# A change to a kernel

A Trainium2 kernel in Tile. Each change is traced through the code before it is run; then its result is given, and at the end why.

## The inputs

From the reference program:

~~~python
D_MODEL = 1024
BATCH = 1
SEQ = 256
DEPTH = 2
GRID_W = 64
EPS = 1e-6
Q_BLOCK = 128
ROPE_THETA = 10000.0
NEG_INF = -1e30
N_GROUPS = 4
GROUP_WIDTH = D_MODEL // N_GROUPS
MIX_WIDTH = N_GROUPS * GROUP_WIDTH
D_FF = 256 * ((8 * D_MODEL // 3 + 255) // 256)
NA_HEAD_DIM = 64
NA_HEADS = GROUP_WIDTH // NA_HEAD_DIM
NA_KH = 8
NA_KW = 16
MLA_HEADS = 4
MLA_V = GROUP_WIDTH // MLA_HEADS
MLA_NOPE = 64
MLA_ROPE = 32
MLA_Q_RANK = D_MODEL // 4
MLA_KV_RANK = D_MODEL // 8
DIFF_HEADS = 4
DIFF_V = GROUP_WIDTH // DIFF_HEADS
DIFF_QK = DIFF_V // 2
GQA_HEADS = 4
GQA_KV_HEADS = 2
GQA_DIM = GROUP_WIDTH // GQA_HEADS
T5_BUCKETS = 32
T5_MAX_DIST = 128
A_IN = 3 * NA_HEADS * NA_HEAD_DIM
B_IN = MLA_Q_RANK + MLA_KV_RANK + MLA_ROPE
C_IN = 3 * DIFF_HEADS * DIFF_V
D_IN = (GQA_HEADS + 2 * GQA_KV_HEADS) * GQA_DIM
IN_WIDTH = A_IN + B_IN + C_IN + D_IN
IN_SPLITS = [A_IN, A_IN + B_IN, A_IN + B_IN + C_IN]
DEPTH_2 = 1
HEAD_DIM = 64
RMS_EPS = 1e-6
NEG_INF_2 = -1e30
MOBA_TOPK = 3
def setup_inputs(seed=0):
    out = dict(first_inputs(seed))
    for name, value in second_inputs(seed + 1).items():
        if name != "x":
            out[name + "_2"] = value
    return out
def setup_inputs(seed=0):
    import zlib
    import numpy as np
    out = dict(_drawn_inputs(seed))
    spreads = {}
    factors = {'na_q_norm': 3.113,
     'na_k_norm': 3.04,
     'mla_q_lat_norm': 3.051,
     'mla_q_norm': 3.572,
     'mla_k_norm': 2.885,
     'diff_q_norm': 4.296,
     'diff_k_norm': 3.743,
     'gqa_q_norm': 3.563,
     'gqa_k_norm': 2.885,
     'ffn2_norm': 2.677,
     'pool_scale_2': 2.994,
     'sink_logits_2': 27.181}
    for name, (base, spread) in spreads.items():
        noise = np.random.default_rng([zlib.crc32(name.encode()), seed]).standard_normal(out[name].shape)
        drawn = base * np.exp(spread * noise) if base else spread * noise
        out[name] = __import__('jax').numpy.asarray(drawn.astype(out[name].dtype))
    for name, factor in factors.items():
        out[name] = (out[name] * factor).astype(out[name].dtype)
    return out
~~~

## The kernel

This version passes the check below. Parts that the changes do not touch are left out, as marked.

~~~python
import math
from contextlib import ExitStack
import numpy as np
import concourse.bass as bass
import concourse.tile as tile
from concourse import mybir
from concourse._compat import with_exitstack
F = mybir.dt.float32
R = mybir.dt.float32r
ACTF = mybir.ActivationFunctionType
ALU = mybir.AluOpType
AX = mybir.AxisListType
S = 256
D = 1024
# ... lines 15 to 49 left out
class Clock:
# ... lines 51 to 76 left out
    def ring(self, tag, bufs, ap):
        r = self.rings.setdefault(tag, [])
        r.append(ap.tensor.name)
        if len(r) > bufs:
            old = r[-1 - bufs]
            t = max((e[2] for b in (self.writes, self.reads) for e in b.pop(old, ())),
                    default=0.0)
            self._note(self.reads, ap, t, "dma")
# ... lines 85 to 98 left out
class Engine:
    def __init__(self, eng, name, clock, tc):
        self._eng, self._clock, self.name, self._tc = eng, clock, name, tc
    def __getattr__(self, op):
        f = getattr(self._eng, op)
        def call(*args, **kw):
# ... lines 105 to 110 left out
            sb = all(v.space != bass.MemoryType.PSUM for v in aps)
            if self.name == "act":
                cost = 55 + 0.84 * n + sum(93 for k in ("scale", "bias", "accum_out")
                                           if not isinstance(kw.get(k, 1.0), float))
            elif self.name == "dve":
# ... lines 116 to 125 left out
class Weights:
    UNIT = 1024
    def __init__(self, nc, act, dve, clock, stage, whi, wlo):
        self.nc, self.act, self.dve, self.clock = nc, act, dve, clock
# ... lines 130 to 133 left out
    def add(self, ap, k, n, per, cols=None):
        v = ap.rearrange("(k p) n -> p k n", p=128)
        if cols is not None:
# ... lines 137 to 139 left out
        for m in per if isinstance(per, list) else [per] * (k // per):
            assert m * n <= self.UNIT
            self.units.append((v[:, k0:k0 + m, :], m, n))
            k0 += m
        assert k0 == k
    def load(self):
        if self.units:
            src, per, n = self.units.pop(0)
            t = self.stage.tile([128, self.UNIT], F, tag="st", name="st")[:, :per * n]
            self.nc.sync.dma_start(out=t.rearrange("p (k n) -> p k n", n=n), in_=src)
            i = len(self.here) - N_STAGE
            at = max(self.here[-1:] + [self.cut_at[i] + 2000 if i >= 0 else 0.0]) + 1400
            self.here.append(at)
            self.clock.wrote(t, at)
            self.staged.append((t, n))
    def cut(self):
        if not self.staged:
            self.load()
        if self.staged:
            w, cols = self.staged.pop(0)
            m = w.shape[1]
            hi = self.whi.tile([128, self.UNIT], R, tag="hi", name="hi")[:, :m]
            lo = self.wlo.tile([128, self.UNIT], R, tag="lo", name="lo")[:, :m]
            self.clock.ring("hi", N_SPLIT, hi)
            self.clock.ring("lo", N_SPLIT, lo)
            self.act.activation(out=hi, in_=w, func=ACTF.Copy)
            n = len(self.cut_at)
            self.dve.tensor_tensor(out=lo, in0=w, in1=hi, op=ALU.subtract)
            self.cut_at.append(self.clock.t["dve"])
            self.ready.append(tuple(z.rearrange("p (k n) -> p k n", n=cols)
# ... lines 170 to 175 left out
    def get(self):
# ... lines 177 to 179 left out
        return (self.got - 1,) + self.ready.pop(0)
    def end(self, w):
        self.ended.add(w[0])
@with_exitstack
def decoder(ctx, tc, a, out):
    nc = tc.nc
    clock = Clock()
    act, dve, gps = (Engine(e, n, clock, tc) for e, n in (
        (nc.scalar, "act"), (nc.vector, "dve"), (nc.gpsimd, "pool")))
    PSUM = bass.MemoryType.PSUM
# ... lines 190 to 196 stand in the diff
    xt_p = pool("xt", 1)
    big = pool("big", 1)
    ws = Weights(nc, act, dve, clock, pool("stage", N_STAGE), whi_p, wlo_p)
    keep = pool("keep", 1)
    gain_p = pool("gain", 1)
    xg_p = pool("xg", 2)
    junk_p = pool("junk", 1)
    stat = pool("stat", 3)
    b1 = ctx.enter_context(ExitStack())
    wk = pool("wk", 2, b1)
# ... lines 207 to 233 left out
    for nm, n in IN2_ORDER:
        ws.add(a["w_in_2"], 8, n, 1024 // n, (IN2[nm], IN2[nm] + n))
    for c in range(0, 3 * D, 512):
        ws.add(a["w_in_2"], 8, 512, 2, (IN2["g"] + c, IN2["g"] + c + 512))
    for br in "cba":
        ws.add(a[f"w_proj_{br}_2"], 4, D, 1)
    ws.add(a["w_out_2"], 8, D, 1)
    x = keep.tile([128, 2, D], F, name="x")
# ... lines 242 to 247 stand in the diff
        return ap.rearrange("p (h d) -> p h d", d=d)
    def tok(t):
        return slice(t * 128, (t + 1) * 128)
    def half(h):
        return slice(h * 512, (h + 1) * 512)
    def psM():
        ps = mm_p.tile([128, 512], F, tag="mm", name="mmps")
        clock.ring("mm", 4, ps)
        return ps
    def psT():
# ... lines 258 to 266 stand in the diff
        nc.sync.dma_start(out=g, in_=ap.partition_broadcast(128))
        return g
    def mm(ps, lhsT, rhs, start, stop):
        clock.op("pe", _free(rhs) / 2.4 * (4 if rhs.dtype == F else 1) + 3, [ps], [lhsT, rhs])
        nc.tensor.matmul(ps, lhsT=lhsT, rhs=rhs, start=start, stop=stop)
    def T(ps, src):
        clock.op("pe", 110, [ps], [src])
        nc.tensor.transpose(ps, src, ident)
    def acc(pss, xh, xl, w, j, first, last):
        _, wh, wl = w
        for ps, c0, n in pss:
            mm(ps, xh, wh[:, j, c0:c0 + n], first, False)
            mm(ps, xh, wl[:, j, c0:c0 + n], False, False)
        for ps, c0, n in pss:
            mm(ps, xl, wh[:, j, c0:c0 + n], False, last)
    def rpow(ss, n, inv, tag):
        m = stat.tile([128, n], F, tag=f"m{tag}{n}", name="ms")
        dve.tensor_scalar(m, ss, inv, EPS, op0=ALU.mult, op1=ALU.add)
        r = stat.tile([128, n], F, tag=f"r{tag}{n}", name="r")
# ... lines 286 to 288 left out
        I = mybir.dt.int32
        dve.tensor_scalar(r.bitcast(I), m.bitcast(I), -0.5, float(0x5f3759df), op0=ALU.mult,
                          op1=ALU.add)
        q = stat.tile([128, 16], F, tag="q", name="q", bufs=1)[:, :n]
        for _ in range(3):
            dve.scalar_tensor_tensor(out=q, in0=m, scalar=-0.5, in1=r, op0=ALU.mult,
                                     op1=ALU.mult)
            dve.tensor_tensor(out=q, in0=q, in1=r, op=ALU.mult)
            dve.scalar_tensor_tensor(out=r, in0=q, scalar=1.5, in1=r, op0=ALU.add, op1=ALU.mult)
        return r
    def square_sum(src, tag):
        junk = junk_p.tile([128, D], mybir.dt.bfloat16, tag="junk", name="junk")
        ss = stat.tile([128, 1], F, tag="ss" + tag, name="ss")
        act.activation(out=junk[:, :src.shape[1]], in_=src, func=ACTF.Square, accum_out=ss)
        return ss
    def copy(i, out, in_):
        if i % 2:
            dve.tensor_copy(out, in_)
        else:
            act.activation(out=out, in_=in_, func=ACTF.Copy)
    def scaled(out, ps, s):
        act.activation(out=out, in_=ps, func=ACTF.Copy, scale=s)
    def less(lo, ps, s, hi):
        dve.scalar_tensor_tensor(out=lo, in0=ps, scalar=s, in1=hi.bitcast(F), op0=ALU.mult,
                                 op1=ALU.subtract)
    def split_out(hi, lo, ps, scale=None):
        if scale is None:
            act.activation(out=hi, in_=ps, func=ACTF.Copy)
            dve.tensor_tensor(out=lo, in0=ps, in1=hi, op=ALU.subtract)
        else:
            scaled(hi, ps, scale)
            less(lo, ps, scale, hi)
    def trans_split(hi, lo, src, scale=None):
        ps = psT()
        m = src.shape[1] // 128
        for j in range(m):
            T(ps[:, tok(j)], src[:, tok(j)])
        if scale is None or scale.shape[1] == 1:
            split_out(hi, lo, v3(ps[:, :128 * m], 128), scale)
        else:
            for j in range(m):
                scaled(hi[:, j], ps[:, tok(j)], scale[:, j:j + 1])
            for j in range(m):
                less(lo[:, j], ps[:, tok(j)], scale[:, j:j + 1], hi[:, j])
    bg = []
    def spawn(gen, first=False, at=None):
        at = clock.last if at is None else at
        bg.insert(0 if first else len(bg), [gen, at, at])
    def timed(f, *args):
        before, clock.last = clock.last, 0.0
        f(*args)
        end = clock.last
        clock.last = max(before, end)
        return end
    def resume(e):
        clock.last = e[2]
# ... lines 345 to 363 left out
        for _ in range(n):
# ... lines 365 to 368 left out
    def drain_until(cond):
        while not cond():
            if not run_ready():
                e = min((e for e in bg if not callable(e[1])), key=lambda e: e[1])
                clock.wait_pe(e[1])
# ... lines 374 to 377 left out
    class Norm:
# ... lines 379 to 390 left out
        def finish(self, t):
            r = rpow(square_sum(x[:, t, :], f"x{t}"), 1, 1.0 / D, f"x{t}")
            if self.final is not None:
                for h in range(2):
                    sl = x[:, t, half(h)]
                    dve.scalar_tensor_tensor(out=sl, in0=sl, scalar=r,
                                             in1=self.final[:, half(h)],
                                             op0=ALU.mult, op1=ALU.mult)
                r2 = rpow(square_sum(x[:, t, :], "f"), 1, 1.0 / D, "f")
                dve.tensor_tensor(out=r, in0=r, in1=r2, op=ALU.mult)
            rstd[t] = r
    def proj(K, n, per, evac, skew=False):
        ps = [psM() for _ in range(2)]
        per = per if isinstance(per, list) else [per] * (K // per)
        block = len(per) if skew else 1
        k0 = 0
        for u0 in range(0, len(per), block):
            w = [get() for _ in range(block)]
# ... lines 409 to 424 left out
    def wide(order, hi, lo, blocks, evac, before=None):
        nk = len(order)
        pss = [[psM() for _ in range(2)] for _ in range(2)]
        i0 = 0
        for b in blocks:
            w = [get() for _ in range(b)]
            last = i0 + b == nk
            for t in range(2):
                for hs in ((0,), (1,)) if last else ((0, 1),):
                    for i in range(i0, i0 + b):
# ... lines 435 to 437 left out
                        acc([(pss[t][h], h * 512, 512) for h in hs], hi[:, k, tok(t)],
                            lo[:, k, tok(t)], w[i - i0], 0, i == 0, i == nk - 1)
                        if t == 1 and hs[-1] == 1:
                            ws.end(w[i - i0])
                        if i < nk - 1:
                            tick()
                    if last:
                        evac(t, hs[0], pss[t][hs[0]])
            i0 += b
    def ffn(norm_out, first=None):
        hTh = big.tile([128, KF, S], R, tag="bigA", name="hTh")
        hTl = big.tile([128, KF, S], R, tag="bigB", name="hTl")
        for c in range(6):
            n = min(512, DFF - 512 * c)
            g = {}
            def ev_gate(t, ps):
                g[t] = wk.tile([128, 512], F, tag=f"fg{t}", name="fg", bufs=1)
                act.activation(out=g[t][:, :n], in_=ps[:, :n], func=ACTF.Silu, scale=rstd[t])
            def ev_up(t, ps):
                h = wk.tile([128, 512], F, tag=f"fh{t}", name="fh", bufs=1)
                dve.scalar_tensor_tensor(out=h[:, :n], in0=ps[:, :n], scalar=rstd[t],
                                         in1=g[t][:, :n], op0=ALU.mult, op1=ALU.mult)
                ks = slice(4 * c, 4 * c + n // 128)
                spawn(step(trans_split, hTh[:, ks, tok(t)], hTl[:, ks, tok(t)], h[:, :n]), True)
            proj(8, n, first if first and c == 0 else 1024 // n, ev_gate, skew=c == 0)
            proj(8, n, 1024 // n, ev_up)
# ... lines 464 to 560 stand in the diff
        att["busy"] = True
        while i4 < n:
            now = clock.pe
            nxt = [now + 300]
            if i4 < i3:
                nxt.append(y_at[i4])
            if i3 < i2:
                nxt.append(p_at[i3])
            if i2 < i1:
# ... lines 570 to 577 stand in the diff
            elif i3 < i2 and p_at[i3] <= now and i3 == i4 and have_v():
                y_at[i3] = timed(values, i3)
# ... lines 580 to 593 stand in the diff
                    scored()
                yield 0
            else:
                yield max(now + 100, min(nxt))
    def mixers(l, cols, rows, nlam, norm_out):
        yT = big.tile([128, 2, 11, S], R, tag="bigA", name="yT")
        yTh, yTl = yT[:, 0], yT[:, 1]
        scratch = big.tile([128, KF * S], F, tag="bigB", name="scratch")
        bias = scratch[:, 0:4096].rearrange("p (t h k) -> p t h k", t=2, h=8)
# ... lines 603 to 606 left out
        for i, src in enumerate((a["t5b"], a["nab"][l])):
            for t in range(2):
                nc.sync.dma_start(out=bias[:, t, 4 * i:4 * i + 4, :],
                                  in_=src[:, tok(t), :].rearrange("h q k -> q h k"))
# ... lines 611 to 615 left out
        def square(src):
            sq = scratch[:, 4864:4864 + _free(src)]
            if len(src.shape) == 3:
                sq = heads(sq, src.shape[2])
            act.activation(out=sq, in_=src, func=ACTF.Square)
            return sq
        def head_rstd(u, h, d, tag):
            ss = stat.tile([128, h], F, tag=f"hss{h}", name="hss")
            dve.reduce_sum(out=ss, in_=heads(square(u), d), axis=AX.X)
            return rpow(ss, h, 1.0 / d, tag)
        def by_head(out, in_, r, h, d):
            dve.tensor_tensor(out=out, in0=in_, in1=r[:, :h, None].to_broadcast([128, h, d]),
                              op=ALU.mult)
        def new_y():
            return wk.tile([128, 2, 256], F, tag="y", name="y")
        def new_yn(t):
            return wk.tile([128, 256], F, tag="yn", name="yn", bufs=1)
        def new_v(nh):
            return wk.tile([128, 2, nh, 64], F, tag="v", name="v", bufs=3)
        def new_qk(i):
            if i % 2 == 0:
                return tuple(v3(xg_p.tile([128, D], F, tag="xg", name="qkT"), 256)
                             for _ in range(2))
            return tuple(wk.tile([128, 4, 256], F, tag=n, name=n, bufs=1) for n in ("qT", "kT"))
        def post_rms(y, beta, k0):
            def post(t):
# ... lines 642 to 646 left out
                dve.scalar_tensor_tensor(out=yn, in0=y[:, t, :], scalar=r, in1=row(beta),
                                         op0=ALU.mult, op1=ALU.mult)
# ... lines 649 to 652 left out
            return post
        def ev_u(u):
            return lambda t, ps: scaled(u[:, t, :], ps, rstd[t])
        def ev_v(v):
            return lambda t, ps: scaled(v[:, t, :, 0:64], heads(ps[:, :256]), rstd[t])
        def pair(z, j):
            return z[:, j].bitcast(R), z[:, j + 2].bitcast(R)
        def qk_transposed(u, new, colq, colk, scale, hd, free=None):
            qcol = stat.tile([128, 1], F, tag="qcol", name="qcol")
            dve.scalar_tensor_tensor(out=qcol, in0=col(colq), scalar=scale, in1=col(colk),
                                     op0=ALU.mult, op1=ALU.mult)
            nh = 512 // hd
            rs = []
            for t in range(2):
                rs.append(head_rstd(u[:, t, :], nh, hd, "h"))
                yield 0
            yield
            for t in range(2):
                uh = heads(u[:, t, :], hd)
                by_head(uh, uh, rs[t], nh, hd)
# ... lines 673 to 676 left out
            qT, kT = new()
# ... lines 678 to 689 left out
        def latent(um, w):
# ... lines 691 to 702 left out
            rq, rk, ssr, cg, qs, ks, rs, kds = ({} for _ in range(8))
            for t in range(2):
# ... lines 705 to 708 left out
                cg[t] = wk.tile([128, 384], F, tag="pr", name="cg")
                dve.tensor_tensor(out=cg[t], in0=u[:, :384], in1=row("lat"), op=ALU.mult)
# ... lines 711 to 718 left out
            for t in range(2):
# ... lines 720 to 723 left out
                q = qs[t] = heads(wk.tile([128, 512], F, tag=f"fh{t}", name="qe",
                                          bufs=1)[:, :384], 96)
                scaled(q, heads(ps[:, :384], 96), rq[t])
# ... lines 727 to 729 left out
                kv = heads(ps, 128)
                k = ks[t] = heads(wk.tile([128, 384], F, tag="pr", name="ke"), 96)
# ... lines 732 to 737 left out
            for t in range(2):
                u = um[t]
                ss = stat.tile([128, 8], F, tag="hss8", name="hss")
                dve.reduce_sum(out=ss[:, 0:4], in_=square(qs[t]), axis=AX.X)
                dve.reduce_sum(out=ss[:, 4:8], in_=square(ks[t][:, :, 0:64]), axis=AX.X)
                dve.tensor_scalar(ss[:, 4:8], ss[:, 4:8], ssr[t], None, op0=ALU.add)
                kr = stat.tile([128, 32], F, tag="kr", name="kr", bufs=2)
                kd = kds[t] = stat.tile([128, 32], F, tag="kd", name="kd", bufs=2)
                for o in (0, 16):
                    dve.tensor_tensor(out=kd[:, o:o + 16], in0=u[:, 400 - o:416 - o],
                                      in1=mB[:, t, 1, o:o + 16], op=ALU.mult)
                dve.tensor_tensor(out=kr, in0=u[:, 384:416], in1=mA[:, t, 1], op=ALU.mult)
                dve.tensor_tensor(out=kd, in0=kd, in1=kr, op=ALU.add)
                rs[t] = rpow(ss, 8, 1.0 / 96, "hm")
# ... lines 752 to 754 left out
            for t in range(2):
                q, k, r = qs[t], ks[t], rs[t]
                by_head(q, q, r, 4, 96)
                by_head(k[:, :, 0:64], k[:, :, 0:64], r[:, 4:8], 4, 64)
                by_head(k[:, :, 64:96], kds[t][:, None, :].to_broadcast([128, 4, 32]),
                        r[:, 4:8], 4, 32)
                qr = q[:, :, 64:96]
                tm = heads(scratch[:, 5376 + 128 * t:5504 + 128 * t], 32)
                for o in (0, 16):
                    dve.tensor_tensor(
                        out=tm[:, :, o:o + 16], in0=qr[:, :, 16 - o:32 - o],
                        in1=mB[:, t, 0, o:o + 16][:, None, :].to_broadcast([128, 4, 16]),
                        op=ALU.mult)
                dve.tensor_tensor(out=qr, in0=qr,
                                  in1=mA[:, t, 0][:, None, :].to_broadcast([128, 4, 32]),
                                  op=ALU.mult)
# ... lines 771 to 773 left out
            qT, kT = new_qk(1)
            for t in range(2):
                for src, dst in ((qs[t], qT), (ks[t], kT)):
                    ps = v3(psT(), 128)
                    for h in range(4):
                        T(ps[:96, h, :], src[:, h, :])
                    if dst is qT:
                        scaled(dst[:96, :, tok(t)], ps[:96], qcol[:96])
                    else:
                        copy(t, dst[:96, :, tok(t)], ps[:96])
                    yield 0
# ... lines 785 to 797 stand in the diff
            qT, kT = yield from qk_transposed(u, lambda: new_qk(0), "diff_q", "diff_k",
                                              32 ** -0.5, 32)
            gcol = stat.tile([128, 1], F, tag="gcol", name="gcol")
            dve.tensor_scalar(gcol, col("subln"), 1.0 - lambda_init(l), None, op0=ALU.mult)
            def post(t):
                r = head_rstd(y[:, t, :], 4, 64, "hy")
                yield
                yield lambda: "yn" not in held
                held.add("yn")
                yn = new_yn(t)
                by_head(heads(yn), heads(y[:, t, :]), r, 4, 64)
                yield
                trans_split(yTh[:, 4:6, tok(t)], yTl[:, 4:6, tok(t)], yn, gcol)
                held.discard("yn")
# ... lines 812 to 825 stand in the diff
            qT, kT = yield from qk_transposed(u, lambda: new_qk(0), "na_q", "na_k",
                                              64 ** -0.5, 64, lambda: "diff_s" in finished)
            yield lambda: (4, 1) in finished
# ... lines 829 to 841 stand in the diff
            u = [w[:, 0:384] for w in ug]
            v = [heads(w[:, 384:512]) for w in ug]
            g = row("gqa")
            for t in range(2):
                for z, s in ((0, 0.125), (1, 1.0)):
                    for tab, c0, g0 in ((gA, 64, 128 * z), (gB, 128, 128 * z + 64)):
                        dve.scalar_tensor_tensor(
                            out=tab[:, t, z], in0=cst[:, t, c0:c0 + 64], scalar=s,
                            in1=g[:, g0:g0 + 64], op0=ALU.mult, op1=ALU.mult)
            rs, prs = [], []
            for t in range(2):
                rs.append(head_rstd(u[t], 6, 64, "h"))
                yield 0
            yield
            for t in range(2):
                u6 = heads(u[t])
                by_head(u6, u6, rs[t], 6, 64)
                pr = heads(wk.tile([128, 384], F, tag="gpr", name="pr"))
                tm = heads(wk.tile([128, 384], F, tag="prt", name="prt", bufs=1))
                for z, (h0, h1) in enumerate(((0, 4), (4, 6))):
                    n = h1 - h0
                    us, ts = (w[:, h0:h1, :].rearrange("p h (c e i) -> p h c e i", c=2, e=2)
                              for w in (u6, tm))
                    bs = gB[:, t, z].rearrange("p (c e i) -> p c e i", c=2, e=2)
                    for e in range(2):
                        for c in range(2):
                            dve.tensor_tensor(
                                out=ts[:, :, c, e, :], in0=us[:, :, c, 1 - e, :],
                                in1=bs[:, c, e, :][:, None, :].to_broadcast([128, n, 16]),
                                op=ALU.mult)
                    dve.tensor_tensor(
                        out=u6[:, h0:h1, :], in0=u6[:, h0:h1, :],
                        in1=gA[:, t, z][:, None, :].to_broadcast([128, n, 64]), op=ALU.mult)
                sh = "p (s hp) d -> p s hp d"
                dve.tensor_tensor(
                    out=pr[:, 0:4, :].rearrange("p (hp s) d -> p s hp d", s=2),
# ... lines 878 to 881 left out
                prs.append(pr)
                yield 0
            yield lambda: "mla_s" in finished
            qT, kT = new_qk(1)
            for t in range(2):
                pr = prs[t]
                ps = psT()
                for j in range(3):
                    T(ps[:, tok(j)], pr[:, 2 * j:2 * j + 2, :].rearrange("p h d -> p (h d)"))
                p3 = v3(ps, 128)
                split_out(qT[:, 0:2, tok(t)].bitcast(R), qT[:, 2:4, tok(t)].bitcast(R), p3[:, 0:2])
                split_out(kT[:, 0, tok(t)].bitcast(R), kT[:, 2, tok(t)].bitcast(R), p3[:, 2])
                yield 0
            yield
            yield lambda: (2, 1) in finished
# ... lines 897 to 910 stand in the diff
        spawn(differential(ud, vd), at=proj(8, 512, 2, ev_u(ud), skew=True))
        um = [wk.tile([128, 512], F, tag=f"fg{t}", name="um", bufs=1)[:, :416] for t in range(2)]
        w = []
        spawn(latent(um, w),
              at=proj(8, 416, 2, lambda t, ps: scaled(um[t], ps[:, :416], rstd[t])))
        proj(8, 256, 4, ev_v(vd))
        finished.add("diff_v")
        w += [get(), get()]
        un = wk.tile([128, 2, 512], F, tag="u", name="u")
        vn = new_v(4)
        spawn(neighbourhood(un, vn), at=proj(8, 512, 2, ev_u(un)))
# ... lines 922 to 924 left out
        def ev_gqa(t, ps):
            if not ug:
                drain_until(lambda: "mla_um" in finished)
                ug.extend(wk.tile([128, 512], F, tag=f"fg{i}", name="ug", bufs=1)
                          for i in range(2))
            scaled(ug[t], ps, rstd[t])
        at = proj(8, 512, 2, ev_gqa)
        spawn(grouped(ug), at=at)
# ... lines 933 to 945 left out
    warm = psT()
    for _ in range(WARM):
        mm(warm[:, 0:128], zero, zero, True, True)
# ... lines 949 to 951 left out
    spawn(step(nrm.half, 1, 0), at=0)
    spawn(step(nrm.half, 1, 1), at=0)
    spawn(step(nrm.finish, 0), at=0)
    spawn(step(nrm.finish, 1), at=0)
    for l in range(L):
        ffn(Norm(gains[:, 3 * l + 1]), FIRST if l == 0 else None)
        if l == 0:
            nc.sync.dma_start(out=cst, in_=a["cst"].rearrange("(t p) c -> p t c", p=128))
            for n in (3, 6):
                dve.tensor_tensor(out=gains[:, n], in0=gains[:, n], in1=gains[:, 7 + n // 6],
                                  op=ALU.mult)
        rows = sc.tile([128, NROWS], F, tag="rows", name="rows")
        nc.sync.dma_start(out=rows, in_=a["rows"][l].partition_broadcast(128))
        cols = stat.tile([128, NCOLS], F, tag="cols", name="cols", bufs=2)
# ... lines 966 to 968 left out
        lp = stat.tile([128, 2, 32], F, tag="lp", name="lp", bufs=1)
        dve.tensor_tensor(out=lp, in0=lr[:, :, 0, :], in1=lr[:, :, 1, :], op=ALU.mult)
        ls = stat.tile([128, 2], F, tag="ls", name="ls", bufs=1)
        dve.reduce_sum(out=ls, in_=lp, axis=AX.X)
        act.activation(out=ls, in_=ls, func=ACTF.Exp)
        nlam = stat.tile([128, 1], F, tag="nlam", name="nlam", bufs=2)
        dve.tensor_tensor(out=nlam, in0=ls[:, 1:2], in1=ls[:, 0:1], op=ALU.subtract)
        dve.tensor_scalar(nlam, nlam, -lambda_init(l), None, op0=ALU.add)
        mixers(l, cols, rows, nlam, Norm(gains[:, 3 * l + 2]))
        ffn(Norm(gains[:, 3 * l + 3], load_gain(a["final_norm"][l])))
    b1.close()
    one = pool("one", 1)
    wk = pool("wk2", 2)
# ... lines 982 to 994 left out
    nsink = one.tile([128, 8], F, name="nsink")
    nc.sync.dma_start(out=nsink, in_=a["sink_logits_2"].partition_broadcast(128))
    dve.tensor_scalar(nsink, nsink, -1.0, None, op0=ALU.mult)
    r8 = one.tile([128, 2], F, name="r8")
    vm = one.tile([128, 2, 8, 64], F, name="vm")
    vs = one.tile([128, 2, 2, 64], F, name="vs")
    fin2 = set()
    def mask(i, n):
        return masks[:, i:i + n, :].rearrange("p a b -> p (a b)")
    def new_qk():
        return tuple(one.tile([128, 4, S], F, tag=n, name=n) for n in ("qT", "kT"))
    def ev_to(dst, c0=0):
        return lambda t, ps: scaled(dst[:, t, c0:c0 + 512], ps, rstd[t])
    def ev_cq(t, ps):
        dve.tensor_scalar(r8[:, t:t + 1], rstd[t], 0.125, None, op0=ALU.mult)
        scaled(um[:, t, 0:512], ps, r8[:, t:t + 1])
    def ev_bq(t, ps):
        scaled(ub[:, t, 0:512].rearrange("p (hp s d) -> p s hp d", s=2, d=64),
               ps.rearrange("p (s hp d) -> p s hp d", s=2, d=64), r8[:, t:t + 1])
    def ev_bkv(t, ps):
        scaled(ub[:, t, 512:640], ps[:, 0:128], rstd[t])
        scaled(vs[:, t], heads(ps[:, 128:256]), rstd[t])
    yc, yb = (wk.tile([128, 2, 512], F, tag="y", name="y") for _ in range(2))
    ya = one.tile([128, 2, 512], F, name="ya")
    def done(what):
        def post(t):
# ... lines 1021 to 1023 left out
        return post
    def moba():
        qT, kT = new_qk()
        for t in range(2):
            for i, dst in enumerate((qT, kT)):
                ps = psT()
                for j in range(4):
                    T(ps[:, tok(j)], um[:, t, 512 * i + 128 * j:512 * i + 128 * j + 128])
                copy(i, dst[:, :, tok(t)], v3(ps, 128))
                yield 0
# ... lines 1034 to 1046 stand in the diff
        qT, kT = new_qk()
        for t in range(2):
            ps = psT()
            for j in range(4):
                T(ps[:, tok(j)], ub[:, t, tok(j)])
            copy(0, qT[:, :, tok(t)], v3(ps, 128))
            yield 0
            ps = psT()
            T(ps[:, :128], ub[:, t, 512:640])
            copy(1, kT[:, 0, tok(t)], ps[:, :128])
            yield 0
        fin2.add("swa_T")
# ... lines 1059 to 1072 stand in the diff
        for t in range(2):
            ps = psT()
            for g in range(4):
                for k in range(t + 1):
                    mm(ps[:, tok(g)], ua[:, k, tok(g)], band[:, t + k, g, :], k == 0, k == t)
            copy(t, pT[t], v3(ps, 128))
            yield 0
        yield
        for t in range(2):
            ps = psT()
            for g in range(4):
                mm(ps[:, tok(g)], pT[t][:, g, :], pw[:, g, :], True, True)
            dve.tensor_tensor(out=ya[:, t, :], in0=ps, in1=psc, op=ALU.mult)
            yield 0
        fin2.add("pool")
    def silus():
        yield lambda: "z" in fin2 and (1, 1) in fin2
        for i in (2, 1, 0):
            act.activation(out=z[i], in_=z[i], func=ACTF.Silu)
            fin2.add(("z", i))
            yield
    def gated(br, y):
# ... lines 1095 to 1097 left out
        for t in range(2):
            dve.tensor_tensor(out=y[:, t, :], in0=y[:, t, :], in1=z[br][:, t, :], op=ALU.mult)
# ... lines 1100 to 1107 left out
    spawn(moba(), at=proj(8, 512, 2, lambda t, ps: scaled(vm[:, t], heads(ps), rstd[t])))
    proj(8, 512, 2, ev_bq)
    spawn(swa(), at=proj(8, 256, 4, ev_bkv))
    spawn(pooling(), at=proj(8, 512, 2, ev_to(ua)))
# ... lines 1112 to 1118 left out
    for br, y in ((2, yc), (1, yb), (0, ya)):
# ... lines 1120 to 1124 left out
    for i in (2, 1, 0):
        act.activation(out=gates[i], in_=gates[i], func=ACTF.Sigmoid)
    mTh = xt_p.tile([128, 8, S], R, tag="xTh", name="mTh")
    mTl = xt_p.tile([128, 8, S], R, tag="xTl", name="mTl")
    def merge(br):
        def evac(t, h, ps):
            g, m = gates[br][:, t, half(h)], merged[:, t, half(h)]
            dve.tensor_tensor(out=g, in0=ps, in1=g, op=ALU.mult)
# ... lines 1133 to 1144 left out
    def last(t, h, ps):
# ... lines 1146 to 1150 left out
        dve.tensor_tensor(out=xg[t][:, half(h)], in0=sl, in1=gf[:, half(h)], op=ALU.mult)
# ... lines 1152 to 1264 left out
~~~

## The check

Each version is built for the chip and then run in the instruction-level simulator with its race detector on. The run must end, and the outputs must be finite and agree with the reference within bounds. A version can fail by a data race, a semaphore race, a deadlock, NaN or inf, wrong values, a read of memory that it has not written, or a refusal by the build. The simulator fills memory that was never written with NaN and refuses most reads of bytes that still belong to an earlier tile. Tile gives a tile its slot at its first write; tiles of one tag take their slots in the order in which the code first writes them, while other ready work may be reordered; a deadlock over slots is found when the kernel is built.

## Change 1, to the kernel above

~~~diff
--- before.py
+++ after.py
@@ -190,7 +190,7 @@
     def pool(name, bufs, stack=ctx, **kw):
         return stack.enter_context(tc.tile_pool(name=name, bufs=bufs, **kw))
     mm_p = pool("mm", 4, space=PSUM)
-    s_p = [pool(f"s{i}", 1, space=PSUM) for i in range(2)]
+    s_p = pool("s", 1, space=PSUM)
     t_p = pool("tp", 2, space=PSUM)
     const = pool("const", 1)
     whi_p, wlo_p = pool("whi", N_SPLIT), pool("wlo", N_SPLIT)
@@ -242,6 +242,8 @@
     xTh = xt_p.tile([128, 8, S], R, tag="xTh", name="xTh")
     xTl = xt_p.tile([128, 8, S], R, tag="xTl", name="xTl")
     rstd = {}
+    def by_pair(ap):
+        return ap.rearrange("p (a b d) -> p a b d", b=2, d=64)
     def v3(ap, n):
         return ap.rearrange("p (k n) -> p k n", n=n)
     def heads(ap, d=64):
@@ -258,9 +260,9 @@
         ps = t_p.tile([128, 512], F, tag="t", name="tps")
         clock.ring("t", 2, ps)
         return ps
-    def psS(i):
-        ps = s_p[i].tile([128, 256], F, tag="s", name="sps")
-        clock.ring(f"s{i}", 1, ps)
+    def psS():
+        ps = s_p.tile([128, 2, 2, 256], F, tag="s", name="sps")
+        clock.ring("s", 1, ps)
         return ps
     def load_gain(ap):
         g = gain_p.tile([128, D], F, tag="g", name="gain")
@@ -464,97 +466,113 @@
         wide(range(KF), hTh, hTl, [1] * (KF - 4) + [4],
              lambda t, h, ps: norm_out.update(t, h, ps, 0.5), lambda k, t: k < KF - 2 or not bg)
     att = {"busy": False, "pt": 0}
-    def softmax_pv(jobs, post, scored=None, have_v=lambda: True):
-        n = len(jobs)
-        diff = "nlam" in jobs[0]
-        ns = 1 if diff else 2
-        E, PT, YT, yts = {}, {}, {}, {}
+    def softmax_pv(groups, post, scored=None, have_v=lambda: True):
+        n = len(groups)
+        diff = "nlam" in groups[0]
+        E, PT, YT = {}, {}, {}
+        def two(ap):
+            return ap.rearrange("p (a b) -> p a b", b=2)
         def scores(i):
-            jb = jobs[i]
-            w = jb["nk"] * 128
-            ps = [psS(s) for s in range(2)]
-            e = E[i] = wk.tile([128, 2, 256], F, tag="E", name="E")
-            for s in range(2):
-                q, k = jb["qk"][s]
-                if not isinstance(q, tuple):
-                    mm(ps[s][:, :w], q, k, True, True)
-                    continue
-                mm(ps[s][:, :w], q[0], k[0], True, False)
-                mm(ps[s][:, :w], q[0], k[1], False, False)
-                mm(ps[s][:, :w], q[1], k[0], False, True)
-            nm = stat.tile([128, 2], F, tag="nm", name="nm")
-            if jb["bias"] is not None:
-                mx = stat.tile([128, 2], F, tag="mx", name="mx")
+            g = groups[i]
+            w = g["nk"] * 128
+            ps = psS()
+            es = E[i] = [wk.tile([128, 2, 256], F, tag="E", name="E") for _ in range(2)]
+            for p in range(2):
                 for s in range(2):
-                    dve.tensor_tensor_reduce(
-                        out=e[:, s, :w], in0=ps[s][:, :w], in1=jb["bias"][s], scale=1.0,
-                        scalar=-3e38, op0=ALU.add, op1=ALU.max, accum_out=mx[:, s:s + 1])
-                dve.tensor_scalar(nm, mx, -1.0, None, op0=ALU.mult)
-                src = [e[:, s, :w] for s in range(2)]
+                    q, k = g["qk"][p][s]
+                    o = ps[:, s, p, :w]
+                    if not isinstance(q, tuple):
+                        mm(o, q, k, True, True)
+                        continue
+                    mm(o, q[0], k[0], True, False)
+                    mm(o, q[0], k[1], False, False)
+                    mm(o, q[1], k[0], False, True)
+            nm = stat.tile([128, 4], F, tag="nm", name="nm")
+            if g["bias"] is not None:
+                mx = stat.tile([128, 4], F, tag="mx", name="mx")
+                for p in range(2):
+                    for s in range(2):
+                        dve.tensor_tensor_reduce(
+                            out=es[p][:, s, :w], in0=ps[:, s, p, :w], in1=g["bias"][p][s],
+                            scale=1.0, scalar=-3e38, op0=ALU.add, op1=ALU.max,
+                            accum_out=mx[:, 2 * p + s:2 * p + s + 1])
+                    dve.tensor_scalar(nm[:, 2 * p:2 * p + 2], mx[:, 2 * p:2 * p + 2], -1.0, None,
+                                      op0=ALU.mult)
             else:
-                src = [ps[s][:, :w] for s in range(2)]
                 for s in range(2):
-                    dve.tensor_reduce(out=nm[:, s:s + 1], in_=src[s], axis=AX.X, op=ALU.max,
-                                      negate=True)
-            if "nsink" in jb:
-                dve.tensor_tensor(out=nm, in0=nm, in1=jb["nsink"], op=ALU.min)
-                es = stat.tile([128, 2], F, tag="es", name="es")
-                dve.tensor_tensor(out=es, in0=nm, in1=jb["nsink"], op=ALU.subtract)
-                act.activation(out=es, in_=es, func=ACTF.Exp)
-            sm = stat.tile([128, 2], F, tag="sm", name="sm")
-            for s in range(2):
-                act.activation(out=e[:, s, :w], in_=src[s], func=ACTF.Exp, bias=nm[:, s:s + 1],
-                               accum_out=sm[:, s:s + 1])
-            if "nsink" in jb:
-                dve.tensor_tensor(out=sm, in0=sm, in1=es, op=ALU.add)
-            rs = jb["rs"] = stat.tile([128, 2], F, tag="rs", name="rs", bufs=6)
+                    dve.tensor_reduce(out=two(nm)[:, :, s], in_=ps[:, s, :, :w], axis=AX.X,
+                                      op=ALU.max, negate=True)
+            if "nsink" in g:
+                dve.tensor_tensor(out=two(nm), in0=two(nm), in1=g["nsink"], op=ALU.min)
+                ex = stat.tile([128, 4], F, tag="es", name="es")
+                dve.tensor_tensor(out=two(ex), in0=two(nm), in1=g["nsink"], op=ALU.subtract)
+                act.activation(out=ex, in_=ex, func=ACTF.Exp)
+            sm = stat.tile([128, 4], F, tag="sm", name="sm")
+            for p in range(2):
+                for s in range(2):
+                    e, c = es[p][:, s, :w], 2 * p + s
+                    act.activation(out=e, in_=e if g["bias"] is not None else ps[:, s, p, :w],
+                                   func=ACTF.Exp, bias=nm[:, c:c + 1], accum_out=sm[:, c:c + 1])
+            if "nsink" in g:
+                dve.tensor_tensor(out=sm, in0=sm, in1=ex, op=ALU.add)
+            rs = g["rs"] = stat.tile([128, 4], F, tag="rs", name="rs", bufs=6)
             dve.reciprocal(out=rs, in_=sm)
             if diff:
-                cf = stat.tile([128, 1], F, tag="cf", name="cf")
-                dve.scalar_tensor_tensor(out=cf, in0=sm[:, 0:1], scalar=jb["nlam"],
-                                         in1=rs[:, 1:2], op0=ALU.mult, op1=ALU.mult)
-                dve.scalar_tensor_tensor(out=e[:, 0, :], in0=e[:, 1, :], scalar=cf,
-                                         in1=e[:, 0, :], op0=ALU.mult, op1=ALU.add)
+                cf = stat.tile([128, 2], F, tag="cf", name="cf")
+                dve.scalar_tensor_tensor(out=cf, in0=two(sm)[:, :, 0], scalar=g["nlam"],
+                                         in1=two(rs)[:, :, 1], op0=ALU.mult, op1=ALU.mult)
+                for p in range(2):
+                    dve.scalar_tensor_tensor(out=es[p][:, 0, :], in0=es[p][:, 1, :],
+                                             scalar=cf[:, p:p + 1], in1=es[p][:, 0, :],
+                                             op0=ALU.mult, op1=ALU.add)
         def transposes(i):
-            nk = jobs[i]["nk"]
-            ps = psT().rearrange("p (s k q) -> p s k q", s=2, k=2)
-            PT[i] = wk.tile([128, 2, 2, 128], F, tag="PT", name="PT")
-            for s in range(ns):
-                for k in range(nk):
-                    T(ps[:, s, k, :], E[i][:, s, tok(k)])
-            copy(0, PT[i][:, :ns, :nk, :], ps[:, :ns, :nk, :])
+            nk = groups[i]["nk"]
+            PT[i] = []
+            if diff:
+                ps = psT().rearrange("p (s k q) -> p s k q", s=2, k=2)
+                pt = wk.tile([128, 2, 2, 128], F, tag="PT", name="PT")
+                for p in range(2):
+                    for k in range(nk):
+                        T(ps[:, p, k, :], E[i][p][:, 0, tok(k)])
+                copy(0, pt, ps)
+                PT[i] = [pt]
+            else:
+                for p in range(2):
+                    ps = psT().rearrange("p (s k q) -> p s k q", s=2, k=2)
+                    pt = wk.tile([128, 2, 2, 128], F, tag="PT", name="PT")
+                    for s in range(2):
+                        for k in range(nk):
+                            T(ps[:, s, k, :], E[i][p][:, s, tok(k)])
+                    copy(p, pt[:, :, :nk, :], ps[:, :, :nk, :])
+                    PT[i].append(pt)
             del E[i]
         def values(i):
-            jb = jobs[i]
-            ps = psT()[:, :128]
-            for s in range(ns):
-                r = slice(64 * s, 64 * s + 64)
-                for k in range(jb["nk"]):
-                    mm(ps[r, :], jb["v"][s][k], PT[i][:, s, k, :], k == 0, k == jb["nk"] - 1)
-            if diff and i % 2 == 0:
-                yts[0] = wk.tile([128, 128], F, tag="yt", name="yt")
-            elif not diff:
-                yts[0] = wk.tile([128, 128], F, tag="yt", name="yt")
-            yt = YT[i] = yts[0]
-            if diff:
-                r = slice(64 * (i % 2), 64 * (i % 2) + 64)
-                copy(0, yt[r, :], ps[0:64, :])
-            else:
-                copy(0, yt, ps)
+            g = groups[i]
+            w = 128 if diff else 256
+            ps = psT()[:, :w]
+            for p, pt in enumerate(PT[i]):
+                for s in range(2):
+                    v = g["v"][s] if diff else g["v"][p][s]
+                    for k in range(g["nk"]):
+                        mm(ps[64 * s:64 * s + 64, tok(p)], v[k], pt[:, s, k, :], k == 0,
+                           k == g["nk"] - 1)
+            yt = YT[i] = wk.tile([128, 256], F, tag="yt", name="yt", bufs=1)[:, :w]
+            copy(0, yt, ps)
             del PT[i]
         def finish(i):
-            if diff and i % 2 == 0:
-                return
-            ps = psT()[:, :128]
-            T(ps, YT[i])
+            g, yt = groups[i], YT.pop(i)
+            w = yt.shape[1]
+            ps = psT()[:, :w]
+            for p in range(w // 128):
+                T(ps[:, tok(p)], yt[:, tok(p)])
             if diff:
-                for j in (i - 1, i):
-                    dve.tensor_scalar(jobs[j]["y"], ps[:, 64 * (j % 2):64 * (j % 2) + 64],
-                                      jobs[j]["rs"][:, 0:1], None, op0=ALU.mult)
+                dve.tensor_tensor(out=g["y"], in0=heads(ps),
+                                  in1=two(g["rs"])[:, :, 0:1].to_broadcast([128, 2, 64]),
+                                  op=ALU.mult)
             else:
-                dve.tensor_tensor(out=jobs[i]["y"], in0=heads(ps),
-                                  in1=jobs[i]["rs"][:, :, None].to_broadcast([128, 2, 64]),
-                                  op=ALU.mult)
+                dve.tensor_tensor(
+                    out=g["y"], in0=ps.rearrange("p (a b d) -> p a b d", a=2, b=2),
+                    in1=two(g["rs"])[:, :, :, None].to_broadcast([128, 2, 2, 64]), op=ALU.mult)
         i1 = i2 = i3 = i4 = 0
         e_at, p_at, y_at = {}, {}, {}
         yield lambda: not att["busy"]
@@ -570,8 +588,8 @@
                 nxt.append(e_at[i2])
             if i4 < i3 and y_at[i4] <= now:
                 end = timed(finish, i4)
-                t = jobs[i4]["t"]
-                if post and (i4 == n - 1 or jobs[i4 + 1]["t"] != t):
+                t = groups[i4]["t"]
+                if post and (i4 == n - 1 or groups[i4 + 1]["t"] != t):
                     spawn(post(t), True, end)
                 i4 += 1
                 yield 0
@@ -580,14 +598,14 @@
                 att["pt"] -= 1
                 i3 += 1
                 yield 0
-            elif i2 < i1 and att["pt"] < 2 and e_at[i2] <= now:
+            elif i2 < i1 and att["pt"] < 1 and e_at[i2] <= now:
                 p_at[i2] = timed(transposes, i2)
                 att["pt"] += 1
                 i2 += 1
                 if i2 == n:
                     att["busy"] = False
                 yield 0
-            elif i1 < n and i1 - i2 < 2 and (i1 == 0 or e_at[i1 - 1] <= now + 300):
+            elif i1 < n and i1 == i2:
                 e_at[i1] = timed(scores, i1)
                 i1 += 1
                 if i1 == n and scored:
@@ -785,13 +803,13 @@
             yield
             jobs = []
             for t in range(2):
-                for p in range(2):
-                    hs = (2 * p, 2 * p + 1)
-                    jobs.append(dict(
-                        t=t, nk=2, bias=None,
-                        qk=[(qT[:96, h, tok(t)], kT[:96, h, :]) for h in hs],
-                        v=[[v[:, k, h, 0:64] for k in range(2)] for h in hs],
-                        y=heads(y[:, t, tok(p)])))
+                jobs.append(dict(
+                    t=t, nk=2, bias=None,
+                    qk=[[(qT[:96, 2 * p + s, tok(t)], kT[:96, 2 * p + s, :]) for s in range(2)]
+                        for p in range(2)],
+                    v=[[[v[:, k, 2 * p + s, 0:64] for k in range(2)] for s in range(2)]
+                       for p in range(2)],
+                    y=by_pair(y[:, t, :])))
             yield from softmax_pv(jobs, post_rms(y, "mla_beta", 2), lambda: finished.add("mla_s"))
         def differential(u, v):
             y = new_y()
@@ -812,14 +830,15 @@
                 finished.add((4, t))
             jobs = []
             for t in range(2):
-                for h in range(4):
-                    rs = [slice(64 * (h % 2) + 32 * m, 64 * (h % 2) + 32 * m + 32)
-                          for m in range(2)]
+                for j in range(2):
+                    rs = [slice(64 * j + 32 * m, 64 * j + 32 * m + 32) for m in range(2)]
                     jobs.append(dict(
-                        t=t, nk=2, bias=[bias[:, t, h, :]] * 2, nlam=nlam,
-                        qk=[(pair(qT[r, :, tok(t)], h // 2), pair(kT[r], h // 2)) for r in rs],
-                        v=[[v[:, k, h, 0:64] for k in range(2)]],
-                        y=y[:, t, 64 * h:64 * h + 64]))
+                        t=t, nk=2, bias=[[bias[:, t, 2 * p + j, :]] * 2 for p in range(2)],
+                        nlam=nlam,
+                        qk=[[(pair(qT[r, :, tok(t)], p), pair(kT[r], p)) for r in rs]
+                            for p in range(2)],
+                        v=[[v[:, k, 2 * p + j, 0:64] for k in range(2)] for p in range(2)],
+                        y=by_pair(y[:, t, :])[:, :, j, :]))
             yield from softmax_pv(jobs, post, lambda: finished.add("diff_s"),
                                   lambda: "diff_v" in finished)
         def neighbourhood(u, v):
@@ -829,13 +848,15 @@
             y = new_y()
             jobs = []
             for t in range(2):
-                for p in range(2):
-                    jobs.append(dict(
-                        t=t, nk=2, bias=[bias[:, t, 4 + 2 * p + s, :] for s in range(2)],
-                        qk=[(pair(qT[64 * s:64 * s + 64, :, tok(t)], p),
-                             pair(kT[64 * s:64 * s + 64], p)) for s in range(2)],
-                        v=[[v[:, k, 2 * p + s, 0:64] for k in range(2)] for s in range(2)],
-                        y=heads(y[:, t, tok(p)])))
+                jobs.append(dict(
+                    t=t, nk=2, bias=[[bias[:, t, 4 + 2 * p + s, :] for s in range(2)]
+                                     for p in range(2)],
+                    qk=[[(pair(qT[64 * s:64 * s + 64, :, tok(t)], p),
+                          pair(kT[64 * s:64 * s + 64], p)) for s in range(2)]
+                        for p in range(2)],
+                    v=[[[v[:, k, 2 * p + s, 0:64] for k in range(2)] for s in range(2)]
+                       for p in range(2)],
+                    y=by_pair(y[:, t, :])))
             yield from softmax_pv(jobs, post_rms(y, "na_beta", 0),
                                   have_v=lambda: "na_v" in finished)
         def grouped(ug):
@@ -897,14 +918,13 @@
             y = new_y()
             jobs = []
             for t in range(2):
-                for hp in range(2):
-                    jobs.append(dict(
-                        t=t, nk=2, bias=None,
-                        qk=[(pair(qT[64 * s:64 * s + 64, :, tok(t)], hp),
-                             pair(kT[64 * s:64 * s + 64], 0))
-                            for s in range(2)],
-                        v=[[v[k][:, s, :] for k in range(2)] for s in range(2)],
-                        y=y[:, t, :].rearrange("p (s hp d) -> p s hp d", s=2, d=64)[:, :, hp, :]))
+                jobs.append(dict(
+                    t=t, nk=2, bias=None,
+                    qk=[[(pair(qT[64 * s:64 * s + 64, :, tok(t)], hp),
+                          pair(kT[64 * s:64 * s + 64], 0)) for s in range(2)]
+                        for hp in range(2)],
+                    v=[[[v[k][:, s, :] for k in range(2)] for s in range(2)]] * 2,
+                    y=y[:, t, :].rearrange("p (s hp d) -> p hp s d", s=2, d=64)))
             yield from softmax_pv(jobs, post_rms(y, "gqa_beta", 6))
         ud = wk.tile([128, 2, 512], F, tag="u", name="u")
         vd = new_v(4)
@@ -1034,13 +1054,16 @@
         yield
         jobs = []
         for t in range(2):
-            for hp in range(4):
+            for h0 in (0, 2):
+                hps = (h0, h0 + 1)
                 jobs.append(dict(
-                    t=t, nk=t + 1, bias=[mask(1 - t, t + 1)] * 2,
-                    qk=[(qT[64 * s:64 * s + 64, hp, tok(t)],
-                         kT[64 * s:64 * s + 64, hp, 0:128 * (t + 1)]) for s in range(2)],
-                    v=[[vm[:, k, 2 * hp + s, 0:64] for k in range(t + 1)] for s in range(2)],
-                    y=heads(yc[:, t, tok(hp)])))
+                    t=t, nk=t + 1, bias=[[mask(1 - t, t + 1)] * 2] * 2,
+                    qk=[[(qT[64 * s:64 * s + 64, hp, tok(t)],
+                          kT[64 * s:64 * s + 64, hp, 0:128 * (t + 1)]) for s in range(2)]
+                        for hp in hps],
+                    v=[[[vm[:, k, 2 * hp + s, 0:64] for k in range(t + 1)] for s in range(2)]
+                       for hp in hps],
+                    y=by_pair(yc[:, t, 128 * h0:128 * h0 + 256])))
         yield from softmax_pv(jobs, done(2), lambda: fin2.add("moba_s"))
     def swa():
         yield lambda: "moba_s" in fin2
@@ -1059,14 +1082,16 @@
         yield
         jobs = []
         for t in range(2):
-            for hp in range(4):
+            for h0 in (0, 2):
                 jobs.append(dict(
-                    t=t, nk=t + 1, bias=[mask(1, 1) if t == 0 else mask(2, 2)] * 2,
-                    nsink=nsink.rearrange("p (s hp) -> p s hp", s=2)[:, :, hp],
-                    qk=[(qT[64 * s:64 * s + 64, hp, tok(t)],
-                         kT[64 * s:64 * s + 64, 0, 0:128 * (t + 1)]) for s in range(2)],
-                    v=[[vs[:, k, s, 0:64] for k in range(t + 1)] for s in range(2)],
-                    y=yb[:, t, :].rearrange("p (s hp d) -> p s hp d", s=2, d=64)[:, :, hp, :]))
+                    t=t, nk=t + 1, bias=[[mask(1, 1) if t == 0 else mask(2, 2)] * 2] * 2,
+                    nsink=nsink.rearrange("p (s hp) -> p hp s", s=2)[:, h0:h0 + 2, :],
+                    qk=[[(qT[64 * s:64 * s + 64, hp, tok(t)],
+                          kT[64 * s:64 * s + 64, 0, 0:128 * (t + 1)]) for s in range(2)]
+                        for hp in (h0, h0 + 1)],
+                    v=[[[vs[:, k, s, 0:64] for k in range(t + 1)] for s in range(2)]] * 2,
+                    y=yb[:, t, :].rearrange("p (s hp d) -> p hp s d", s=2, d=64)
+                    [:, h0:h0 + 2]))
         yield from softmax_pv(jobs, done(1))
     def pooling():
         pT = [v3(gates[1][:, t, 512:1024], 128) for t in range(2)]
~~~

### Trace

1. The diff by hunk.
- `s_p`: two one-buffer PSUM pools become one.
- `by_pair`: a view `p (a b d) -> p a b d`.
- `psS()`: one tile `[128, 2, 2, 256]` fp32, tag "s".
- `scores`: four scores per group, two "E" tiles, `nm/mx/sm/rs/es` widen to 4 columns, `cf` to 2.
- `transposes`: one "PT" tile for diff, two otherwise; `copy(p, ...)` uses VectorE for p=1.
- `values`: outputs at `ps[64*s:64*s+64, tok(p)]`; "yt" becomes `[128,256]`, bufs=1.
- `finish`: one or two transposes, one broadcast multiply.
- Loop guards: `att["pt"] < 1`, `i1 == i2`.
- Six job builders regrouped: MLA, diff, NA, GQA, moba, swa.

2. PSUM space. The tile is 1024 fp32 = 4 KiB = 2 banks per partition. The total is mm 4 + s 2 + tp 2 = 8 banks, which fits. The index order is `[p, s, pair, 256]`, so s=0 is bank A (columns 0-511) and s=1 is bank B. `ps[:, s, p, :w]` starts at 512s+256p with w ≤ 256 and stays inside one bank.

3. Do row tiles collide in a bank? The Trainium skill, "PSUM — Partial Sum Buffer", says different row tiles may not write one bank at the same time.
- NA, GQA, moba, swa: rows `64*s:64*s+64`, so s selects both row tile and bank; both p share the row tile.
- diff: `rs[m]` = rows 64j+32m, passed as s, so each bank has one row tile within a group.
- MLA: rows `:96` throughout.
- Between diff groups j=0 and j=1 the row tile changes, but `psS()` allocates a new tile with bufs=1. Its first write waits for the release of the old tile, which follows the VectorE reads of every old matmul result.

Each bank therefore sees one row tile per tile lifetime.

4. Written-bits in the score banks. Issue order: (p0,s0) start, acc, stop; (p0,s1); (p1,s0); (p1,s1). Does the start of (p1,s0) damage (p0,s0) in bank A? The same page states that `first_mm` clears bits, not data, and that matmuls start and complete in program order. (p0,s0) has issued all three matmuls by then, so its sum is complete and its data stays.

5. Written-bits in `values`. Non-diff order: p0s0 (partitions 0-63, columns 0-127, k=0,1), p0s1 (partitions 64-127), p1s0 (partitions 0-63, columns 128-255), p1s1. Each group opens with `k == 0` and closes before the next opens. All use K=128 rows, so there is one row tile. All 256 columns and 128 partitions are written before `copy(0, yt, ps)`. For diff, `PT[i] = [pt]`, w=128, and s indexes the pair: `v = g["v"][s]` is head 2s+j and `pt[:, s]` was transposed from `E[i][p=s][:, 0]`. These match.

6. Readers of the score tile. With `bias=None`, VectorE reads `ps[:, s, :, :w]` (all of bank s) while ScalarE later reads `ps[:, s, p, :w]`. The exp takes `bias=nm[:, c:c+1]`, which the reduce on that same bank writes, so it follows. Same-bank pairs of two engines inside one tile are also serialised by Tile. Bias-free groups (MLA, GQA) have nk=2, so w=256 and every column read was written. With bias, only VectorE reads PSUM, one PSUM input each.

7. Column indices. `two(nm)[:, :, s]` is columns s and 2+s, and the reduce output is `[128, 2]` over p, giving c = 2p+s, the `c` of the exp loop. `mx[:, 2p+s]` agrees. `cf[:, p]` = sm[2p]·nlam·rs[2p+1], and `es[p][:,0] += cf·es[p][:,1]`; scaling by rs[2p] in `finish` through `two(g["rs"])[:, :, 0:1]` gives e0/sm0 + nlam·e1/sm1. In diff `finish`, transposed columns 0-63 are pair 0 and 64-127 pair 1; `by_pair(y)[:, :, j, :]` at a=p is head 2p+j. Bias `bias[:, t, 2p+j]`, and qk at rows 64j.. of chunk p, are head 2p+j as well: the old h%2=j, h//2=p.

8. The remaining builders. After transposing `yt[:, tok(p)]`, column 128p+64s+d holds (p,s), read as `a=p, b=s`.
- MLA and NA: head 2p+s in qk, v, bias and `by_pair(y)`.
- GQA: `y` as `p hp s d`, v lists repeated over p, k chunk 0.
- moba, h0=2: `yc[:, t, 256:512]`, hp 2 and 3, `vm` heads 4..7 of 8.
- swa, h0=2: `nsink` as `p hp s` sliced `[2:4]` gives `[128,2,2]` against `two(nm)`; `yb` is sliced the same way.

All four line up with the old indices.

9. Unwritten memory at nk=1 (moba and swa, t=0). w=128: `es[p][:, s, :128]` is written, and T reads `tok(0)` only. The copy moves `[:, :, :1, :]` and `values` reads k=0 only. The diff path copies the whole `ps`, and nk=2 with p in 0..1 writes all four blocks. Every stat column is written in each branch.

10. Slot deadlock on "E" (bufs 2). One `scores` call takes both slots. `i1 == i2` admits scores(i) only after transposes(i-1) was issued, and that call holds the last readers. Across mixers, `att["busy"] = False` comes at `i2 == n`, after the last transposes. Both slots are thus releasable from earlier code.

11. "PT" (bufs 2). Trip: pt=0, transposes(0) takes two tiles, pt=1; transposes(1) is barred until values(0) lowers pt to 0. The counter lives in the shared `att`, so a following mixer is barred too until the earlier one issues its last `values`. Can `have_v()` stall this? It bars only `values`, and "diff_v" is added by the main thread after `proj`; the line for "na_v" is left out.

12. "yt" (bufs 1). Inside one call `i3 == i4` forces finish(i-1) before values(i). Across calls, mixer A may have issued values(n-1) but not finish(n-1) when B reaches values(0). Can it? B needs pt=0, then transposes, then `p_at <= now`; `p_at` lies after further PE work and a copy, whereas A's `y_at` is the end of a copy issued earlier, and A wakes at `min(nxt)` including `y_at[i4]`. The printed `yield lambda: (4, 1) in finished` and `(2, 1) in finished` hold NA and GQA until the previous post. For diff to MLA and moba to swa, the order rests on the clock model; `run_ready` is left out. If B did go first, its `yt` write would wait on A's later-traced transposes, which need a "t" slot (bufs 2). B's `values` tile holds one slot and the other stays obtainable, so a cycle is not certain.

13. Operands. No GpSimd or DMA touches PSUM. The strided `tensor_reduce` output, the 4-dim broadcast in `finish` (three free dims) and the fp32 transposes all take partitions from dim 0. `copy(1, ...)` is a VectorE PSUM read into SBUF, ordered by Tile after its T writes. SBUF: "yt" goes from 2×512 B to 1×1024 B; the stat tiles grow by a few bytes each.

14. Weighing. No fault is certain: banks, bits and indices close in steps 3 to 9. The riskiest new access is two score groups sharing a bank, closed by `o = ps[:, s, p, :w]` putting the row tile index s on the bank. What remains possible is a slot cycle on the single "yt" across overlapping mixers, which `att["pt"] < 1` makes unlikely, and a refusal of a new operand shape. The version should pass.

Verdict before the run: it passes the check (chance of passing: 80 in 100).

### Result

The version passed the check. It also gave the right result on a Trainium2 chip.

## Why change 1 passed

A near version failed with a data race:

~~~text
PsumBankConflict: PSUM bank conflict (core 0): PE WRITE(sps_2050) and the earlier PE WRITE(sps_2050) both use PSUM bank 4, partitions 0-31, and nothing orders them: the earlier instruction is PE instruction #1079 and engine PE is only synchronized with PE instructions through #1050. PSUM collision: two Tensor Engine matmuls from different row tiles (stationary operands at SBUF partitions 0 and 64, tiling mode 32x128) write the same PSUM bank quadrant (partitions 0-127 and 0-127) without ordering. The PE array runs different row tiles of one tiling mode concurrently; on trn2 this is NRT error 1004 (PSUM_COLLISION) at 4 or more fp32 columns per matmul and silently wrong sums at 1-2 columns.
[cut]
~~~

From that version to this one:

~~~diff
--- before.py
+++ after.py
@@ -832,13 +832,12 @@
             for t in range(2):
                 for j in range(2):
-                    rs = [[slice(64 * p + 32 * m, 64 * p + 32 * m + 32) for m in range(2)]
-                          for p in range(2)]
+                    rs = [slice(64 * j + 32 * m, 64 * j + 32 * m + 32) for m in range(2)]
                     jobs.append(dict(
-                        t=t, nk=2, bias=[[bias[:, t, 2 * j + p, :]] * 2 for p in range(2)],
+                        t=t, nk=2, bias=[[bias[:, t, 2 * p + j, :]] * 2 for p in range(2)],
                         nlam=nlam,
-                        qk=[[(pair(qT[r, :, tok(t)], j), pair(kT[r], j)) for r in rs[p]]
+                        qk=[[(pair(qT[r, :, tok(t)], p), pair(kT[r], p)) for r in rs]
                             for p in range(2)],
-                        v=[[v[:, k, 2 * j + p, 0:64] for k in range(2)] for p in range(2)],
-                        y=heads(y[:, t, tok(j)])))
+                        v=[[v[:, k, 2 * p + j, 0:64] for k in range(2)] for p in range(2)],
+                        y=by_pair(y[:, t, :])[:, :, j, :]))
             yield from softmax_pv(jobs, post, lambda: finished.add("diff_s"),
                                   lambda: "diff_v" in finished)
~~~

The tightest place is the new score tile `[128, 2, 2, 256]`. In `o = ps[:, s, p, :w]`, s picks the bank (512 fp32 each), and p=0 and p=1 now share it. Before the change each s had its own pool and each job a fresh tile.

The rule comes from the Trainium skill, "PSUM — Partial Sum Buffer": different row tiles may not write one bank at the same time. The message says the same.

The near version sliced `slice(64 * p + 32 * m, 64 * p + 32 * m + 32)`, so p moved the operands. Bank s=0 took rows 0-31 from p=0 and rows 64-95 from p=1. That fits the message: two writes to `sps_2050` in bank 4, "stationary operands at SBUF partitions 0 and 64, tiling mode 32x128". The 32-row slices belong to the differential builder, the only place where the two versions differ, and only s=0 pairs partitions 0 and 64, so this is the pair.

This version writes `rs = [slice(64 * j + 32 * m, 64 * j + 32 * m + 32) for m in range(2)]`. With j fixed per group, both p use the same rows, and p only picks the chunk in `pair(kT[r], p)`. A new j comes with a new `psS()` tile. Bias, v and `y` follow head 2p+j. The near version on a chip: not run.

The trace in hindsight. One sentence of step 12 is false: the two waits do not hold NA and GQA "until the previous post". `(4, 1)` comes from the post of the differential mixer and `(2, 1)` carries MLA's index from `post_rms(y, "mla_beta", 2)`, each two mixers back in spawn order, so MLA to NA and NA to GQA also rest on the clock model. Step 3 decided it: it put the row tile on s, the bank index, for every builder but MLA, whose rows are `:96` throughout, and closed the change of j through the fresh `psS()` tile. The `rs` line that keeps p off the operand rows is the one the near version lacks. Step 11 rested on a left-out line for "na_v". Step 12 rested on the left-out `run_ready` and on the clock model. The result settles both doubts of step 14: the build found no slot cycle on "yt", and it refused no new operand shape.

To carry over. When a change packs several matmul outputs into one PSUM tile, list for each bank the start partition of every stationary operand that writes it. Where the outputs share a bank's partition quadrants and nothing orders the matmuls of one tiling mode, the index that moves the operand rows must select the bank or a new tile, not columns within a bank.
